# Moving part of the FFN weight hi/lo split from the Vector engine to ScalarE negation plus an accumulating GpSimd DMA

A Trainium2 kernel in raw Bass, reviewed for correctness before it was run.

## The reference

~~~python
import math
import jax, jax.numpy as jnp
from jax import lax
import numpy as np
D_MODEL = 2048
BATCH = 1
SEQ = 256
DEPTH = 1
PLE_DIM = 256
D_FF = 5632
EPS = 1e-6
MLA_HEADS = 8
QK_NOPE = 128
QK_ROPE = 64
QK_HEAD = QK_NOPE + QK_ROPE
V_HEAD = 128
Q_LORA = 512
KV_LORA = 256
ROPE_BASE = 10000.0
Q_BLOCK = 128
MLA_OUT = MLA_HEADS * V_HEAD
MLA_IN = Q_LORA + KV_LORA + QK_ROPE
RWKV_HEAD = 64
RWKV_HEADS = 16
RWKV_DIM = RWKV_HEADS * RWKV_HEAD
DECAY_LORA = 64
AAA_LORA = 64
GATE_LORA = 128
GN_EPS = 64e-5
RWKV_IN = 3 * RWKV_DIM + DECAY_LORA + AAA_LORA + GATE_LORA
D_MIX = MLA_OUT + RWKV_DIM
D_IN = MLA_IN + RWKV_IN
kernel_name = "hymba_mla_rwkv7_macaron_ple"
def rmsnorm(x, g, eps=EPS):
    xf = x.astype(jnp.float32)
    y = xf * lax.rsqrt(jnp.mean(xf * xf, axis=-1, keepdims=True) + eps)
    return (y * g.astype(jnp.float32)).astype(x.dtype)
def swiglu(h, w_gate, w_up, w_down):
    return (jax.nn.silu(h @ w_gate) * (h @ w_up)) @ w_down
def rope_tables(seq_len, dtype):
    inv_freq = 1.0 / (ROPE_BASE ** (jnp.arange(0, QK_ROPE, 2, dtype=jnp.float32) / QK_ROPE))
    ang = jnp.arange(seq_len, dtype=jnp.float32)[:, None] * inv_freq[None, :]
    return jnp.cos(ang)[:, None, :].astype(dtype), jnp.sin(ang)[:, None, :].astype(dtype)
def apply_rope(x, cos, sin):
    x1, x2 = jnp.split(x, 2, axis=-1)
    return jnp.concatenate([x1 * cos - x2 * sin, x2 * cos + x1 * sin], axis=-1)
def mla_group(z_mla, q_a_norm, w_q_b, kv_a_norm, w_kv_b, q_norm, k_norm):
    B, S, _ = z_mla.shape
    q_lat = z_mla[..., :Q_LORA]
    kv_lat = z_mla[..., Q_LORA:Q_LORA + KV_LORA]
    k_pe = z_mla[..., Q_LORA + KV_LORA:]
    q = (rmsnorm(q_lat, q_a_norm) @ w_q_b).reshape(B, S, MLA_HEADS, QK_HEAD)
    kv = (rmsnorm(kv_lat, kv_a_norm) @ w_kv_b).reshape(B, S, MLA_HEADS, QK_NOPE + V_HEAD)
    k_nope, v = kv[..., :QK_NOPE], kv[..., QK_NOPE:]
    k_pe = jnp.broadcast_to(k_pe[:, :, None, :], (B, S, MLA_HEADS, QK_ROPE))
    k = jnp.concatenate([k_nope, k_pe], axis=-1)
    q = rmsnorm(q, q_norm)
    k = rmsnorm(k, k_norm)
    cos, sin = rope_tables(S, q.dtype)
    q = jnp.concatenate([q[..., :QK_NOPE], apply_rope(q[..., QK_NOPE:], cos, sin)], axis=-1)
    k = jnp.concatenate([k[..., :QK_NOPE], apply_rope(k[..., QK_NOPE:], cos, sin)], axis=-1)
    q = q * (1.0 / math.sqrt(QK_HEAD))
    n_blk = S // Q_BLOCK
    qb = q.reshape(B, n_blk, Q_BLOCK, MLA_HEADS, QK_HEAD).transpose(1, 0, 2, 3, 4)
    k_pos = jnp.arange(S)
    def attend(args):
        q_i, blk = args
        s = jnp.einsum('bqhd,bkhd->bhqk', q_i, k).astype(jnp.float32)
        q_pos = blk * Q_BLOCK + jnp.arange(Q_BLOCK)
        causal = k_pos[None, :] <= q_pos[:, None]
        s = jnp.where(causal[None, None], s, -1e30)
        pr = jax.nn.softmax(s, axis=-1).astype(v.dtype)
        return jnp.einsum('bhqk,bkhd->bqhd', pr, v)
    o = lax.map(attend, (qb, jnp.arange(n_blk)))
    return o.transpose(1, 0, 2, 3, 4).reshape(B, S, MLA_OUT)
def rwkv7_group(z_rwkv, mu_shift, w0, w_w2, a0, w_a2, w_g2, k_k, k_a, r_k, ln_x_w, ln_x_b):
    B, S, _ = z_rwkv.shape
    H, N = RWKV_HEADS, RWKV_HEAD
    prev = jnp.pad(z_rwkv, ((0, 0), (1, 0), (0, 0)))[:, :-1]
    zs = z_rwkv + (prev - z_rwkv) * mu_shift
    o1, o2, o3 = RWKV_DIM, 2 * RWKV_DIM, 3 * RWKV_DIM
    o4, o5 = o3 + DECAY_LORA, o3 + DECAY_LORA + AAA_LORA
    r, k, v = zs[..., :o1], zs[..., o1:o2], zs[..., o2:o3]
    w_lo, a_lo, g_lo = zs[..., o3:o4], zs[..., o4:o5], zs[..., o5:]
    w = -jax.nn.softplus(-(w0 + jnp.tanh(w_lo) @ w_w2)) - 0.5
    decay = jnp.exp(-jnp.exp(w.astype(jnp.float32)))
    a = jax.nn.sigmoid(a0 + a_lo @ w_a2)
    g = jax.nn.sigmoid(g_lo) @ w_g2
    kk = (k * k_k).reshape(B, S, H, N).astype(jnp.float32)
    kk = kk / jnp.maximum(jnp.sqrt(jnp.sum(kk * kk, axis=-1, keepdims=True)), 1e-12)
    k = k * (1.0 + (a - 1.0) * k_a)
    def heads(t):
        return t.reshape(B, S, H, N).astype(jnp.float32)
    r_h, k_h, v_h, a_h, w_h = heads(r), heads(k), heads(v), heads(a), heads(decay)
    def step(state, inp):
        r_t, w_t, k_t, v_t, kk_t, a_t = inp
        sa = jnp.einsum('bhvk,bhk->bhv', state, -kk_t)
        state = (state * w_t[:, :, None, :]
                 + sa[..., None] * (kk_t * a_t)[:, :, None, :]
                 + v_t[..., None] * k_t[:, :, None, :])
        return state, jnp.einsum('bhvk,bhk->bhv', state, r_t)
    seq_first = lambda t: jnp.swapaxes(t, 0, 1)
    init = jnp.zeros((B, H, N, N), jnp.float32)
    _, o = lax.scan(step, init, tuple(seq_first(t) for t in (r_h, w_h, k_h, v_h, kk, a_h)))
    o = seq_first(o)
    mu = jnp.mean(o, axis=-1, keepdims=True)
    var = jnp.mean(jnp.square(o - mu), axis=-1, keepdims=True)
    o = (o - mu) * lax.rsqrt(var + GN_EPS)
    o = o * ln_x_w.reshape(H, N).astype(jnp.float32) + ln_x_b.reshape(H, N).astype(jnp.float32)
    bonus = jnp.sum(r_h * k_h * r_k.astype(jnp.float32), axis=-1, keepdims=True) * v_h
    o = (o + bonus).reshape(B, S, RWKV_DIM).astype(z_rwkv.dtype)
    return o * g
def setup_inputs(seed: int = 0) -> dict:
    key = jax.random.key(seed)
    ks = jax.random.split(key, 40)
    f32 = jnp.float32
    def dense(k, shape, fan_in, scale=1.0):
        return jax.random.normal(k, shape, f32) * (scale * fan_in ** -0.5)
    def gain(k, n):
        return 1.0 + 0.02 * jax.random.normal(k, (DEPTH, n), f32)
    L = DEPTH
    return {
        "x": jax.random.normal(ks[0], (BATCH, SEQ, D_MODEL), f32),
        "p": jax.random.normal(ks[1], (DEPTH, BATCH, SEQ, PLE_DIM), f32),
        "norm_ffn1": gain(ks[2], D_MODEL),
        "w1_gate": dense(ks[3], (L, D_MODEL, D_FF), D_MODEL),
        "w1_up": dense(ks[4], (L, D_MODEL, D_FF), D_MODEL),
        "w1_down": dense(ks[5], (L, D_FF, D_MODEL), D_FF),
        "norm_mix": gain(ks[6], D_MODEL),
        "w_in": dense(ks[7], (L, D_MODEL, D_IN), D_MODEL),
        "q_a_norm": gain(ks[8], Q_LORA),
        "w_q_b": dense(ks[9], (L, Q_LORA, MLA_HEADS * QK_HEAD), Q_LORA),
        "kv_a_norm": gain(ks[10], KV_LORA),
        "w_kv_b": dense(ks[11], (L, KV_LORA, MLA_HEADS * (QK_NOPE + V_HEAD)), KV_LORA),
        "q_norm": gain(ks[12], QK_HEAD),
        "k_norm": gain(ks[13], QK_HEAD),
        "mu_shift": jax.random.uniform(ks[14], (L, RWKV_IN), f32),
        "w0": jax.random.normal(ks[15], (L, RWKV_DIM), f32),
        "w_w2": dense(ks[16], (L, DECAY_LORA, RWKV_DIM), DECAY_LORA, 0.5),
        "a0": 0.1 * jax.random.normal(ks[17], (L, RWKV_DIM), f32),
        "w_a2": dense(ks[18], (L, AAA_LORA, RWKV_DIM), AAA_LORA),
        "w_g2": dense(ks[19], (L, GATE_LORA, RWKV_DIM), GATE_LORA),
        "k_k": 0.85 + 0.05 * jax.random.normal(ks[20], (L, RWKV_DIM), f32),
        "k_a": 1.0 + 0.05 * jax.random.normal(ks[21], (L, RWKV_DIM), f32),
        "r_k": 0.1 * jax.random.normal(ks[22], (L, RWKV_HEADS, RWKV_HEAD), f32),
        "ln_x_w": gain(ks[23], RWKV_DIM),
        "ln_x_b": 0.02 * jax.random.normal(ks[24], (L, RWKV_DIM), f32),
        "w_out": dense(ks[25], (L, D_MIX, D_MODEL), D_MIX),
        "norm_ffn2": gain(ks[26], D_MODEL),
        "w2_gate": dense(ks[27], (L, D_MODEL, D_FF), D_MODEL),
        "w2_up": dense(ks[28], (L, D_MODEL, D_FF), D_MODEL),
        "w2_down": dense(ks[29], (L, D_FF, D_MODEL), D_FF),
        "norm_ple": gain(ks[30], D_MODEL),
        "w_ple_gate": dense(ks[31], (L, D_MODEL, D_MODEL), D_MODEL),
        "w_ple_proj": dense(ks[32], (L, PLE_DIM, D_MODEL), PLE_DIM),
    }
def reference(x, p, norm_ffn1, w1_gate, w1_up, w1_down, norm_mix, w_in, q_a_norm, w_q_b,
              kv_a_norm, w_kv_b, q_norm, k_norm, mu_shift, w0, w_w2, a0, w_a2, w_g2, k_k, k_a,
              r_k, ln_x_w, ln_x_b, w_out, norm_ffn2, w2_gate, w2_up, w2_down, norm_ple,
              w_ple_gate, w_ple_proj):
    for i in range(DEPTH):
        x = x + 0.5 * swiglu(rmsnorm(x, norm_ffn1[i]), w1_gate[i], w1_up[i], w1_down[i])
        h = rmsnorm(x, norm_mix[i])
        z = h @ w_in[i]
        o_mla = mla_group(z[..., :MLA_IN], q_a_norm[i], w_q_b[i], kv_a_norm[i], w_kv_b[i],
                          q_norm[i], k_norm[i])
        o_rwkv = rwkv7_group(z[..., MLA_IN:], mu_shift[i], w0[i], w_w2[i], a0[i], w_a2[i],
                             w_g2[i], k_k[i], k_a[i], r_k[i], ln_x_w[i], ln_x_b[i])
        x = x + jnp.concatenate([o_mla, o_rwkv], axis=-1) @ w_out[i]
        x = x + 0.5 * swiglu(rmsnorm(x, norm_ffn2[i]), w2_gate[i], w2_up[i], w2_down[i])
        gate = jax.nn.sigmoid(rmsnorm(x, norm_ple[i]) @ w_ple_gate[i])
        x = x + gate * (p[i] @ w_ple_proj[i])
    return x
_drawn_inputs = setup_inputs
def setup_inputs(seed=0):
    import zlib
    import numpy as np
    out = dict(_drawn_inputs(seed))
    spreads = {}
    factors = {'norm_ffn1': 6.032,
     'norm_mix': 4.043,
     'q_a_norm': 8.0,
     'kv_a_norm': 8.0,
     'q_norm': 8.0,
     'k_norm': 8.0,
     'w_w2': 2.943,
     'a0': 3.825,
     'k_k': 200.0,
     'k_a': 2.87,
     'ln_x_w': 64.0,
     'ln_x_b': 64.0,
     'norm_ffn2': 22.234,
     'norm_ple': 200.0,
     'w_ple_gate': 31.088,
     'p': 8.0,
     'w_ple_proj': 8.0}
    for name, (base, spread) in spreads.items():
        noise = np.random.default_rng([zlib.crc32(name.encode()), seed]).standard_normal(out[name].shape)
        drawn = base * np.exp(spread * noise) if base else spread * noise
        out[name] = __import__('jax').numpy.asarray(drawn.astype(out[name].dtype))
    for name, factor in factors.items():
        out[name] = (out[name] * factor).astype(out[name].dtype)
    return out
~~~

## The kernel before

This version passed the check below.

Parts that the change does not touch are left out, as marked.

~~~python
from collections import namedtuple
from contextlib import ExitStack
import numpy as np
import concourse.bass as bass
from concourse import mybir
F32 = mybir.dt.float32
F32R = mybir.dt.float32r
U32 = mybir.dt.uint32
ALU = mybir.AluOpType
ACT = mybir.ActivationFunctionType
X_AXIS = mybir.AxisListType.X
P = 128
SEQ, D, FF, PLE = 256, 2048, 5632, 256
TT = SEQ // P
KD = D // P
HEADS, NOPE, ROPE, VH = 8, 128, 64, 128
QK = NOPE + ROPE
HALF = ROPE // 2
Q_LORA, KV_LORA = 512, 256
MLA_IN = Q_LORA + KV_LORA + ROPE
RH, RN = 16, 64
RD = RH * RN
LORA = 64 + 64 + 128
RWKV_IN = 3 * RD + LORA
D_IN = MLA_IN + RWKV_IN
EPS, GN_EPS = 1e-6, 64e-5
CHUNK = 64
NCHUNK = SEQ // CHUNK
COLS = 512
BLK = 2048
NFF = FF // COLS
FKT = COLS // P
RAW, WHI, WLO = 3, 3, 2
FFN_BLOCKS = 12 * NFF
FFN1 = 0
WIN = FFN1 + FFN_BLOCKS
WIN_CHUNKS = [(0, Q_LORA), (Q_LORA, KV_LORA + ROPE), (MLA_IN + 3 * RD, LORA)] + \
             [(MLA_IN + COLS * j, COLS) for j in (0, 2, 4, 1, 3, 5)]
NEARLY = 3
QB = WIN + 4 * NEARLY
KVB = QB + HEADS * QK // COLS
WIN2 = KVB + 2
LATE = 4 * (len(WIN_CHUNKS) - NEARLY)
WOUT = WIN2 + LATE
PROJ = WOUT + 16
FFN2 = PROJ + 2
GATE = FFN2 + FFN_BLOCKS
BLOCKS = GATE + 16
def win_block(ci):
    return WIN + 4 * ci if ci < NEARLY else WIN2 + 4 * (ci - NEARLY)
def block_width(n):
    if WIN <= n < QB:
        return 4 * WIN_CHUNKS[(n - WIN) // 4][1]
    return BLK
LEVELS = (1, 2, 4, 8, 16, 32)
Front = namedtuple("Front", "aa sigw pin pinv pex kk bb k2 tmn")
def constant_table():
    s, t = np.arange(P)[:, None], np.arange(P)[None, :]
    same = (s // CHUNK) == (t // CHUNK)
    cs, ct = s % CHUNK, np.arange(CHUNK)[None, :]
    rate = -np.exp(-0.5)
    parts = {
        "ident": s == t,
        "cum_in": rate / 2 * (same & (s <= t)),
        "cum_ex": rate / 2 * (same & (s < t)),
        "cum_all": rate / 2 * ((s // CHUNK) == np.arange(2)[None, :]),
# ... lines 67 to 90 left out
def hybrid_layer(nc, table, w, out):
    where = constant_table()[1]
    ctx = ExitStack()
    with ctx:
# ... lines 95 to 115 left out
        HT = base[0]
# ... lines 117 to 123 left out
        gate_step = sb("gate_step", [P, 3])
        R0 = base[0]
        def const(name):
            a, n = where[name]
            return con[:, a:a + n]
        def phase():
            base[0] = R0
        silu_g = sb("silu_g", [P, TT, COLS])
        h = sb("h", [P, TT, COLS])
        scratch = sb("scratch", [P, D])
        gain_rows = sb("gain_rows", [70, P])
        p_in = sb("p_in", [P, TT, PLE])
        proj = sb("proj", [P, TT, D])
        gate_s = sb("gate_s", [P, 2, TT, COLS])
        last_hT_hi = sb("last_hT_hi", [P, FKT, SEQ], F32R)
        last_hT_lo = sb("last_hT_lo", [P, FKT, SEQ], F32R)
        phase()
        lora_t = sb("lora_t", [P, 3, SEQ])
        q = sb("q", [P, TT, HEADS * QK])
        kv = sb("kv", [P, TT, HEADS * (NOPE + VH)])
        ZM0 = base[0]
        zm = sb("zm", [P, TT, MLA_IN])
        sc0 = sb("sc0", [P, 4, P], at=ZM0)
        sc1 = sb("sc1", [P, 4, SEQ], at=ZM0 + 2048)
        krg = sb("krg", [P, TT, ROPE])
        gqk = sb("gqk", [P, 2, QK])
        ssq = sb("ssq", [P, 3, TT, HEADS])
        mx = sb("mx", [P, 2, 4])
        den = sb("den", [P, 2, 4])
        KR0 = base[0]
        kr = sb("kr", [P, TT, HEADS, ROPE])
        zl = sb("zl", [P, TT, LORA], at=KR0)
        pl = sb("pl", [P, TT, LORA], at=KR0 + 2048)
        T0 = base[0]
        qT = sb("qT", [P, 4, SEQ])
        kT = sb("kT", [P, 4, SEQ])
# ... lines 160 to 164 left out
        PT = [sb("PT0", [P, 4, P], at=T0 + 4096), sb("PT1", [P, 4, P], at=T0 + 6144), sb("PT2", [P, 4, P], at=ZM0)]
# ... lines 166 to 170 left out
        B_ = sb("B_", [P, TT, 256])
        Kd = sb("Kd", [P, TT, 256])
        R_ = sb("R_", [P, TT, 256])
# ... lines 174 to 177 left out
        ART = sb("ART", [P, 2, TT, 2, P])
        BT = sb("BT", [P, 2, SEQ])
        KT = sb("KT", [P, 2, SEQ])
        X = sb("X", [P, 8, CHUNK], at=HT)
        Q = sb("Q", [P, 8, CHUNK], at=HT + 2048)
        pvst = sb("pvst", [P, TT, COLS], at=HT + 4096)
        XT = sb("XT", [P, 8, CHUNK])
        AB0 = base[0]
        AB = sb("AB", [P, 8, 2 * CHUNK])
        AK = sb("AK", [P, 8, 2 * CHUNK])
        Y = sb("Y", [P, 8, RN])
        W1T = sb("W1T", [P, 2, TT, P])
        U = sb("U", [P, TT, 256])
        S = sb("S", [P, 2, RN])
        SP = sb("SP", [P, 2, RN])
# ... lines 193 to 214 left out
        gg_third = sb("gg_third", [P, TT, 256])
        assert base[0] + 9 * 2048 <= WHI0 + 4 * BLK * (WHI + WLO)
        later_front = front_buffers(base[0], "")
        def out_gate(r):
            return (gg[:, 0, :, :], gg[:, 1, :, :], gg_third[:, :, :])[r % 3]
        def fr(r):
            return later_front if r else first_front
        ZZ, GC, WL = (zz_a, zz_b), (gc_a, gc_b), (wl3_a, wl3_b)
        z_dram = nc.dram_tensor("z_scratch", [SEQ + 1, RWKV_IN], F32, kind="Internal").ap()
        PS = ctx.enter_context(nc.psum_tensor("PS", [P, 8, COLS], F32))
        ident = const("ident")
        def sem(name):
            return ctx.enter_context(nc.semaphore(name))
        gain_loaded, ident_loaded, gains_loaded, con_loaded = map(
            sem, ("gain_loaded", "ident_loaded", "gains_loaded", "con_loaded"))
        x_loaded = [sem(f"x_loaded{q}") for q in range(4)]
        first_hi_ready, first_lo_ready, table_loaded = map(sem, ("first_hi_ready", "first_lo_ready", "table_loaded"))
        raw_loaded = [sem(f"raw_loaded{k}") for k in range(RAW)]
        hi_ready, lo_ready, block_used = map(sem, ("hi_ready", "lo_ready", "block_used"))
        gains_turned, banks_read = sem("gains_turned"), sem("banks_read")
        xT_turned, xT_hi_ready, xT_ready = map(sem, ("xT_turned", "xT_hi_ready", "xT_ready"))
        squares, var_ready, rstd_ready = sem("squares"), sem("var_ready"), sem("rstd_ready")
        qk_var, qk_rstd = sem("qk_var"), sem("qk_rstd")
        silu_ready, h_ready, h_turned, hT_hi_ready, hT_ready = map(
            sem, ("silu_ready", "h_ready", "h_turned", "hT_hi_ready", "hT_ready"))
        vec, pool_chain, zero_row = sem("vec"), sem("pool_chain"), sem("zero_row")
        z_evac, lora_stored, zero_stored = sem("z_evac"), sem("lora_stored"), sem("zero_stored")
        z_stored, z_shifted = sem("z_stored"), sem("z_shifted")
        lora_loaded, gqk_loaded = sem("lora_loaded"), sem("gqk_loaded")
        lora_mixed, lora_curved, lora_turned, lora_ready = map(sem, ("lora_mixed", "lora_curved", "lora_turned", "lora_ready"))
        lat_squares, lat_turned, lat_hi, lat_ready = map(sem, ("lat_squares", "lat_turned", "lat_hi", "lat_ready"))
        q_evac, kv_evac, q_squares, k_squares = map(sem, ("q_evac", "kv_evac", "q_squares", "k_squares"))
        q_roped, k_gained, k_scaled, qk_turned, qT_ready, kT_ready = map(
            sem, ("q_roped", "k_gained", "k_scaled", "qk_turned", "qT_ready", "kT_ready"))
        scored, neg_max, exps, probs_ready, probs_turned = map(
# ... lines 250 to 258 left out
        kk_scaled, kk_squared, out_squared = map(sem, ("kk_scaled", "kk_squared", "out_squared"))
        ab_done, ak_done, ab_ready, ak_ready = map(sem, ("ab_done", "ak_done", "ab_ready", "ak_ready"))
        xinit, inv_q, inv_qs, inv_x = map(sem, ("xinit", "inv_q", "inv_qs", "inv_x"))
        low_ready, up_ready = sem("low_ready"), sem("up_ready")
        y_done, y_ready, w1_done, w1_ready, w2_done, w2_ready = map(
            sem, ("y_done", "y_ready", "w1_done", "w1_ready", "w2_done", "w2_ready"))
        ws_done, u_ready, rs_done, rs_copied, ds_done, s_ready, ou_done, ou_read = map(
            sem, ("ws_done", "u_ready", "rs_done", "rs_copied", "ds_done", "s_ready", "ou_done", "ou_read"))
        o_ready, o_turned = sem("o_ready"), sem("o_turned")
        proj_evac, p_loaded, p_turned, p_hi, p_ready, gate_ready, y_added, stored, first_tile_done = map(
            sem, ("proj_evac", "p_loaded", "p_turned", "p_hi", "p_ready", "gate_ready", "y_added", "stored", "first_tile_done"))
        block = ctx.enter_context(nc.Block())
        def f32(t):
            return t.bitcast(F32)
        READ_FFN1, READ_OUT, READ_FFN2 = 2, 2 + 4 * NFF, 6 + 4 * NFF
        def load_block(sp, n, src, it=0):
            kt, c = src.shape[1], src.shape[2]
            if n >= RAW:
                sp.wait_ge(lo_ready, n - RAW + 1 + 12 * it)
            sp.dma_start(raw[:, n % RAW, 0:kt * c].rearrange("p (k c) -> p k c", k=kt), src).then_inc(
                raw_loaded[n % RAW], 16)
        def split_hi(act, n, it=0):
            if n >= BLOCKS:
                return
            wd = block_width(n)
            act.wait_ge(raw_loaded[n % RAW], 16 * (n // RAW + 1) + 64 * it)
            if n >= WHI:
                act.wait_ge(block_used, n - WHI + 1 + 12 * it)
            nc.scalar.activation(whi[:, n % WHI, 0:wd], raw[:, n % RAW, 0:wd], ACT.Copy).then_inc(hi_ready, 1)
        def split_lo(dve, n, it=0):
            if n >= BLOCKS:
                return
            wd = block_width(n)
            dve.wait_ge(hi_ready, n + 1 + 12 * it)
            if n >= WLO:
                dve.wait_ge(block_used, n - WLO + 1 + 12 * it)
            nc.vector.tensor_tensor(wlo[:, n % WLO, 0:wd], raw[:, n % RAW, 0:wd], f32(whi[:, n % WHI, 0:wd]),
                                    ALU.subtract).then_inc(lo_ready, 1)
        def products(pe, n, hi, lo, kts, banks, cols, first, last, it=0):
            pe.wait_ge(lo_ready, n + 1 + 12 * it)
            wd = cols * len(banks)
            for j, kt in enumerate(kts):
                for t in range(TT):
                    for g in range(len(banks)):
                        acc = PS[:, banks[g][t], 0:cols]
                        c = slice(j * wd + g * cols, j * wd + (g + 1) * cols)
                        st, en = first and j == 0, last and j == len(kts) - 1
                        a, b = hi[:, kt, t * P:(t + 1) * P], lo[:, kt, t * P:(t + 1) * P]
                        nc.tensor.matmul(acc, a, whi[:, n % WHI, c], start=st, stop=False)
                        nc.tensor.matmul(acc, a, wlo[:, n % WLO, c], start=False, stop=False)
                        ins = nc.tensor.matmul(acc, b, whi[:, n % WHI, c], start=False, stop=en)
            ins.then_inc(block_used, 1)
        def turn_bank(k, u):
            return 4 + u if k == 2 and u < 2 else 2 + (u % 6 if k == 0 else u % 2)
        def turn_x(pe, k, units):
            for u in units:
                if k == 0 and u % 2 == 0:
                    pe.wait_ge(x_loaded[u // 2], 16)
                if k and u % 2 == 0:
                    pe.wait_ge(banks_read, (READ_FFN1 + 4 * NFF, READ_FFN2, READ_FFN2 + 4 * NFF)[k - 1] - 3 + u // 2)
                if u >= {0: 6, 2: 4}.get(k, 2):
                    pe.wait_ge(xT_ready, 8 * k + u - (1 if k else 5))
                for j in range(2):
                    for t in range(TT):
                        ins = nc.tensor.transpose(PS[:, turn_bank(k, u), j * SEQ + t * P:j * SEQ + (t + 1) * P],
# ... lines 324 to 347 left out
        def h_turn(pe, f, i, it=0, b=6):
            pe.wait_ge(h_ready, NFF * f + i + 1 + it)
            if b == 6:
                pe.wait_ge(banks_read, (READ_FFN1, READ_FFN2)[f] + 4 * i + 4 * it)
# ... lines 352 to 355 left out
            ins.then_inc(h_turned, 1)
        def down(pe, f, n, i, it=0, last=False, turn_next=False):
            h_hi, h_lo = (last_hT_hi, last_hT_lo) if last else (hT_hi, hT_lo)
            for j in range(4):
                if turn_next and j == 2:
                    h_turn(pe, f, i + 1, b=0)
                if j == 0:
                    pe.wait_ge(hT_ready, NFF * f + i + 1 + it)
                if j >= 2 or last:
                    pe.wait_ge(banks_read, (READ_FFN1, READ_FFN2)[f] + 4 * i + j - 1 + 4 * it)
# ... lines 366 to 368 left out
        def first_products(pe):
            for j in range(FKT):
                pe.wait_ge(first_lo_ready if j < FKT // 2 else lo_ready, 1)
                for t in range(TT):
                    acc, c = PS[:, t, :], slice(j * COLS, (j + 1) * COLS)
# ... lines 374 to 376 left out
                    ins = nc.tensor.matmul(acc, b, whi[:, 0, c], start=False, stop=False)
            ins.then_inc(block_used, 1)
        def pe_columns(pe, f, n, i, it=0, turn_next=False):
            pe.wait_ge(silu_ready, NFF * f + i + 1 + it)
            for s in range(4):
                products(pe, n + s, xT_hi, xT_lo, range(4 * s, 4 * s + 4), [(0, 1)], COLS, s == 0, s == 3, it)
# ... lines 383 to 407 left out
        def silu(act, f, B, it=0):
            act.wait_ge(block_used, B + 4 + 12 * it)
            for t in range(TT):
                ins = nc.scalar.activation(silu_g[:, t, :], PS[:, t, :], ACT.Silu, scale=rstd[:, 4 * f + t:4 * f + t + 1])
            ins.then_inc(silu_ready, 1)
        def hT_part_hi(act, f, i, it=0, dst=None, b=6):
            act.wait_ge(h_turned, NFF * f + i + 1 + it)
            nc.scalar.activation((dst or hT_hi)[:, :, :].rearrange("p (b j) s -> p b (j s)", b=2), PS[:, b:b + 2, :],
                                 ACT.Copy).then_inc(hT_hi_ready, 1)
        def act_start(act):
# ... lines 418 to 420 left out
            for c, done in ((slice(0, BLK // 2), first_hi_ready), (slice(BLK // 2, BLK), hi_ready)):
                nc.scalar.activation(whi[:, 0, c], raw[:, 0, c], ACT.Copy).then_inc(done, 1)
            for s in range(1, 4):
                xT_parts_hi(act, 0, (2 * s, 2 * s + 1))
# ... lines 425 to 457 left out
        def hidden(dve, f, n, i, it=0):
            dve.wait_ge(silu_ready, NFF * f + i + 1 + it)
            dve.wait_ge(block_used, n + 12 * it)
            for t in range(TT):
                ins = nc.vector.scalar_tensor_tensor(h[:, t, :], PS[:, 2 + t, :], rstd[:, 4 * f + t:4 * f + t + 1],
                                                     silu_g[:, t, :], ALU.mult, ALU.mult)
            ins.then_inc(h_ready, 1)
        def hT_part_lo(dve, f, i, it=0, dst=None, hi=None, b=6):
            dve.wait_ge(hT_hi_ready, NFF * f + i + 1 + it)
            nc.vector.tensor_tensor((dst or hT_lo)[:, :, :].rearrange("p (b j) s -> p b (j s)", b=2), PS[:, b:b + 2, :],
                                    f32((hi or hT_hi)[:, :, :]).rearrange("p (b j) s -> p b (j s)", b=2),
                                    ALU.subtract).then_inc(hT_ready, 1)
        def update_x(dve, n, j, factor, it=0):
            dve.wait_ge(block_used, n + 1 + 12 * it)
            b = 4 + 2 * (j % 2)
            for t in range(TT):
# ... lines 474 to 476 left out
        def dve_start(dve):
            xT_parts_lo(dve, 0, (0, 1))
            for c, begun, done in ((slice(0, BLK // 2), first_hi_ready, first_lo_ready), (slice(BLK // 2, BLK), hi_ready, lo_ready)):
                dve.wait_ge(begun, 1)
                nc.vector.tensor_tensor(wlo[:, 0, c], raw[:, 0, c], f32(whi[:, 0, c]), ALU.subtract).then_inc(done, 1)
            for s in range(1, 4):
                xT_parts_lo(dve, 0, (2 * s, 2 * s + 1))
# ... lines 484 to 528 left out
        NCH = len(WIN_CHUNKS)
        CHUNK_BANKS = [(4, 5), (6, 7)]
# ... lines 531 to 612 left out
        def z_out(act, ci):
            act.wait_ge(block_used, win_block(ci) + 4)
            cols = WIN_CHUNKS[ci][1]
            if ci > NEARLY:
# ... lines 617 to 622 left out
        def act_w_in(act):
# ... lines 624 to 655 left out
            for j in range(3):
                act.wait_ge(block_used, QB + j + 1)
                for t in range(TT):
                    ins = nc.scalar.activation(q[:, t, j * COLS:(j + 1) * COLS], PS[:, CHUNK_BANKS[(NEARLY + j) % 2][t], :],
# ... lines 660 to 662 left out
            for half in range(2):
                act.wait_ge(block_used, KVB + half + 1)
                for g in range(2):
                    for t in range(TT):
# ... lines 667 to 718 left out
        def factor(dve, col, n, per_dim):
            nc.vector.tensor_scalar(rstd[:, col:col + n], sums[:, col:col + n], 1.0 / per_dim, EPS, ALU.mult, ALU.add).then_inc(
                var_ready, 1)
        def power(ins_out, exponent, done):
            nc.gpsimd.tensor_tensor(ins_out, ins_out, const(exponent).broadcast_to([P, ins_out.shape[1]]), ALU.pow).then_inc(done, 1)
        def rope(dve, v, heads):
# ... lines 725 to 730 left out
            link(dve, nc.vector.tensor_tensor(v1, r[0], r[1], ALU.subtract))
            nc.vector.tensor_tensor(v2, r[2], r[3], ALU.add).then_inc(q_roped if heads > 1 else k_gained, 1)
        def dve_w_in(dve, front, with_decay):
            xT_parts_lo(dve, 1, (4, 5))
# ... lines 735 to 757 left out
            for n in range(QB, WIN2):
                split_lo(dve, n + 1)
                if n == KVB:
# ... lines 761 to 763 left out
                    link(dve, nc.vector.tensor_tensor(pl[:, :, :], pl[:, :, :], mul[:, :].unsqueeze(1).broadcast_to([P, TT, LORA]), ALU.mult))
                    nc.vector.tensor_tensor(zl[:, :, :], zl[:, :, :], pl[:, :, :], ALU.add).then_inc(lora_mixed, 1)
            for b in range(LATE):
                if b < LATE - 1:
                    split_lo(dve, WIN2 + b + 1)
                if b == 1:
                    dve.wait_ge(block_used, WIN2)
                    nc.vector.memset(qrT[64:128, :, :], 0.0)
                    nc.vector.memset(krT[64:128, :, :], 0.0)
# ... lines 773 to 897 left out
        def act_heads_hi(act):
            act.wait_ge(block_used, WOUT)
            act.wait_ge(ho_ready, 2)
            for it in range(2):
# ... lines 902 to 906 left out
        def dve_k(dve):
# ... lines 908 to 912 left out
            link(dve, nc.vector.tensor_tensor(ssq[:, 1, :, :], ssq[:, 1, :, :], ssq[:, 2, :, 0:1].broadcast_to([P, TT, HEADS]), ALU.add))
            nc.vector.tensor_scalar(ssq[:, 1, :, :], ssq[:, 1, :, :], 1.0 / QK, EPS, ALU.mult, ALU.add).then_inc(qk_var, 1)
            link(dve, nc.vector.tensor_tensor(krg[:, :, :], kpe, gqk[:, 1, NOPE:QK].unsqueeze(1).broadcast_to([P, TT, ROPE]), ALU.mult))
            link(dve, nc.vector.tensor_tensor(gqk[:, 1, 0:NOPE], gqk[:, 1, 0:NOPE], gqk[:, 0, 0:NOPE], ALU.mult))
# ... lines 917 to 919 left out
        def dve_q(dve):
            dve.wait_ge(q_squares, 2 * HEADS)
            nc.vector.tensor_scalar(ssq[:, 0, :, :], ssq[:, 0, :, :], 1.0 / QK, EPS, ALU.mult, ALU.add).then_inc(qk_var, 1)
            qr = q4[:, :, :, NOPE:QK]
            link(dve, nc.vector.tensor_tensor(qr, qr, gqk[:, 0, NOPE:QK].unsqueeze(1).unsqueeze(1).broadcast_to([P, TT, HEADS, ROPE]), ALU.mult))
# ... lines 925 to 940 left out
        GROUPS = RH // 4
# ... lines 942 to 946 left out
        def pool_mix(pool, ci):
# ... lines 948 to 952 left out
            pool.wait_ge(z_evac, ci + 1)
            pool.dma_start(pvst[1:P, :, :], zst[0:P - 1, :, :]).then_inc(z_shifted, 16)
            pool.dma_start(pvst[0:1, 1, :], zst[P - 1:P, 0, :]).then_inc(z_shifted, 16)
            pool.wait_ge(z_shifted, 48 * (k + 1))
            pool_tt(pool, pvst[:, :, :], pvst[:, :, :], zst[:, :, :], ALU.subtract)
            pool_tt(pool, pvst[:, :, :], pvst[:, :, :], muz[:, :].unsqueeze(1).broadcast_to([P, TT, COLS]), ALU.mult)
            pool_tt(pool, zst[:, :, :], zst[:, :, :], pvst[:, :, :], ALU.add)
            pool.dma_start(z_dram[1:SEQ + 1, c:c + COLS].rearrange("(t p) c -> p t c", p=P), zst[:, :, :]).then_inc(z_stored, 16)
        def pool_aux(pool):
            pool.wait_ge(con_loaded, 16)
            nc.gpsimd.memset(zeros[:, :], 0.0).then_inc(zero_row, 1)
            pool.wait_ge(zero_row, 1)
            pool.dma_start(z_dram[0, :].rearrange("(p c) -> p c", p=P), zeros[:, :]).then_inc(zero_stored, 16)
            pool.wait_ge(var_ready, 1)
            power(rstd[:, 0:2], "minus_half", rstd_ready)
            pool.wait_ge(var_ready, 2)
            power(rstd[:, 2:4], "minus_half", rstd_ready)
            pool.dma_start(mul[:, :], w["mu_shift"][3 * RD:].unsqueeze(0).broadcast_to([P, LORA])).then_inc(lora_loaded, 16)
            pool.dma_start(gqk[:, 0, :], w["q_norm"].unsqueeze(0).broadcast_to([P, QK])).then_inc(gqk_loaded, 16)
            pool.dma_start(gqk[:, 1, :], w["k_norm"].unsqueeze(0).broadcast_to([P, QK])).then_inc(gqk_loaded, 16)
            for k in range(2):
                pool.wait_ge(var_ready, 3 + k)
                power(rstd[:, 8 + 2 * k:10 + 2 * k], "minus_half", rstd_ready)
            pool.wait_ge(z_evac, 3)
            pool.dma_start(z_dram[1:SEQ + 1, 3 * RD:].rearrange("(t p) c -> p t c", p=P), zl[:, :, :]).then_inc(lora_stored, 16)
            pool.wait_ge(lora_stored, 16)
            pool.wait_ge(zero_stored, 16)
            pool.dma_start(pl[:, :, :], z_dram[0:SEQ, 3 * RD:].rearrange("(t p) c -> p t c", p=P)).then_inc(lora_loaded, 16)
            for k in range(2):
                pool.wait_ge(qk_var, k + 1)
                power(ssq[:, 1 - k, :, :].rearrange("p t h -> p (t h)"), "minus_half", qk_rstd)
            pool.wait_ge(lora_mixed, 1)
            pool.wait_ge(block_used, QB + 3)
            for ci in range(NEARLY, NCH):
                pool_mix(pool, ci)
# ... lines 988 to 1036 left out
        def loaded(r):
            return (group_loaded[r % 2], LOADS * ((r + 1) // 2)) if r else (first_loaded, LOADS)
        def z_loads(engine, r):
            for k in range(3):
                c = bass.ds(256 * r + k * RD, 256)
                engine.dma_start(ZZ[r % 2][:, :, k, :], z_dram[1:SEQ + 1, c].rearrange("(t p) c -> p t c", p=P)).then_inc(
                    loaded(r)[0], 16)
        def gate_loads(engine, r):
            gc, wl3 = GC[r % 2], WL[r % 2]
            cols = bass.ds(256 * r, 256)
            for k, (m, b) in enumerate((("w_w2", "w0"), ("w_a2", "a0"))):
                engine.dma_start(wl3[0:64, k, :], w[m][:, cols]).then_inc(loaded(r)[0], 16)
                engine.dma_start(wl3[64:65, k, :], w[b][cols].unsqueeze(0)).then_inc(loaded(r)[0], 16)
            engine.dma_start(wl3[:, 2, :], w["w_g2"][:, cols]).then_inc(loaded(r)[0], 16)
            for k, name in enumerate(("k_k", "k_a", "r_k")):
                v = w[name] if name != "r_k" else w[name].rearrange("h n -> (h n)")
                engine.dma_start(gc[:, k, :], v[cols].unsqueeze(0).broadcast_to([P, 256])).then_inc(loaded(r)[0], 16)
        def norm_loads(sp, r):
            for k, name in enumerate(("ln_x_w", "ln_x_b")):
                sp.dma_start(lnc[:, k, :], w[name][bass.ds(256 * r, 256)].unsqueeze(0).broadcast_to([P, 256])).then_inc(norm_loaded, 16)
        def sp_rwkv(sp):
            sp.wait_ge(block_used, WOUT)
            sp.wait_ge(z_stored, 48)
            z_loads(sp, 1)
# ... lines 1061 to 1075 left out
        LOADS = 16 * (3 + 5 + 3)
        INV = LEVELS[1:]
        EARLY, LATER = (0, 1), (2, 3, 4)
# ... lines 1079 to 1082 left out
        HALF_BANKS = ((6, 4), (7, 5))
        GATE_PARTS = 5
# ... lines 1085 to 1119 left out
        TURN_BANKS, READ_BANKS = (3, 0, 3, 2), (1, 2)
# ... lines 1121 to 1286 left out
        def act_gates(act, r, part):
            act.wait_ge(lora_out, GATE_PARTS * r + part + 1)
            one, two = PS[:, gate_bank(r, 0), :], PS[:, gate_bank(r, 1), :]
            if part == 0:
                for src, dst in ((one, fr(r).sigw), (two, fr(r).aa)):
                    nc.scalar.activation(dst[:, :, :], tiles(src), ACT.Tanh, scale=0.5).then_inc(gates_ready, 1)
            elif part == 1:
                nc.scalar.activation(fr(r).pinv[:, :, :], tiles(one), ACT.Exp, bias=const("half_from_inv"), scale=-1.0).then_inc(exps_ready, 1)
                nc.scalar.activation(fr(r).pin[:, :, :], tiles(one), ACT.Exp, bias=const("from_in")).then_inc(exps_ready, 1)
            elif part == 2:
# ... lines 1297 to 1349 left out
        def act_state(act, r, nxt):
            for t in range(TT):
                act.wait_ge(w2_done, 2 * r + t + 1)
                nc.scalar.activation(U[:, t, :], PS[:, 6 + t, 0:256], ACT.Copy, scale=-1.0).then_inc(w2_ready, 1)
            act.wait_ge(w1_done, r + 1)
            nc.scalar.activation(W1T[:, :, :, :].rearrange("p a t (c n) -> p c (a t) n", c=2),
# ... lines 1356 to 1393 left out
        def dve_rwkv(dve):
# ... lines 1395 to 1464 left out
            def flip(dst, src, a, b):
                return v.transpose(dst[:, a:b, :].rearrange("p s c -> p (s c)"), src[:, a:b, :].rearrange("p s c -> p (s c)"))
            def inverse(r, levels, nxt, before, heads=False):
                for n in levels:
                    l, last = INV[n], n == len(INV) - 1
# ... lines 1470 to 1525 left out
            def add_inner(r, t):
                dve.wait_ge(rs_copied, 3 * r + t + 1)
                dve.wait_ge(ou_done, 2 * r + t + 1)
                tokens = half(1) if t == 0 else slice(0, P)
                v.tensor_tensor(oo[tokens, t, :], oo[tokens, t, :], PS[tokens, 6 + t, 0:256], ALU.add).then_inc(ou_read, 1)
            def out_centre(r):
                dve.wait_ge(ou_read, 2 * r + 2)
# ... lines 1533 to 1537 left out
            def out_spread(r):
# ... lines 1539 to 1543 left out
                chain(v.reduce_sum(hsg[:, 1, :], by_head(tmp[:, :, :]), axis=X_AXIS))
                v.tensor_scalar(hsg[:, 1, :], hsg[:, 1, :], 1.0 / RN, GN_EPS, ALU.mult, ALU.add).then_inc(out_var, 1)
            def out_last(r):
                dve.wait_ge(norm_used, r + 1)
# ... lines 1548 to 1556 left out
            dve_w_in(dve, front, with_decay)
            dve.wait_ge(block_used, QB + 3)
            chain(v.memset(Q[:, :, :], 0.0))
            reads_out(0)
            scores(0)
            inverse(0, EARLY, None, None, True)
            for it in range(GROUPS):
                nxt = it + 1 if it < GROUPS - 1 else None
                inverse(it, LATER, nxt, None)
                state(it, nxt)
                if nxt is not None:
                    reads_out(nxt)
                add_inner(it, 0)
                add_inner(it, 1)
                if nxt is not None:
                    scores(nxt)
                    out_centre(it)
                    inverse(nxt, EARLY, None, it)
            out_centre(GROUPS - 1)
            out_spread(GROUPS - 1)
            out_last(GROUPS - 1)
            split_lo(dve, WOUT + 2)
            out_lo(GROUPS - 1)
        LAST_PIECES = [(0, slice(D - COLS, D)), (1, slice(D - COLS, D - COLS // 2)), (1, slice(D - COLS // 2, D))]
        def cols_of(name, c, n, k0, k1):
            return w[name].rearrange("(k p) n -> p k n", p=P)[:, k0:k1, c:c + n]
        def last_products(pe):
            n = GATE + 15
            pe.wait_ge(lo_ready, n + 1)
            for t in range(TT):
                for j in range(4):
                    acc, c = PS[:, CHUNK_BANKS[1][t], :], slice(j * COLS, (j + 1) * COLS)
                    a, b = xT_hi[:, 12 + j, t * P:(t + 1) * P], xT_lo[:, 12 + j, t * P:(t + 1) * P]
                    nc.tensor.matmul(acc, a, whi[:, n % WHI, c], start=False, stop=False)
                    nc.tensor.matmul(acc, a, wlo[:, n % WLO, c], start=False, stop=False)
                    ins = nc.tensor.matmul(acc, b, whi[:, n % WHI, c], start=False, stop=j == 3)
                ins.then_inc((first_tile_done, block_used)[t], 1)
        @block.sync
        def _(sp):
            sp.dma_start(ident, table[:, 0:P]).then_inc(ident_loaded, 16)
            sp.dma_start(gain_rows[0:16, :], w["norm_ffn1"].rearrange("(k p) -> k p", p=P)).then_inc(gain_loaded, 16)
            def load_x(q):
                c = slice(q * COLS, (q + 1) * COLS)
                sp.dma_start(x[:, :, c], w["x"].rearrange("(t p) c -> p t c", p=P)[:, :, c]).then_inc(x_loaded[q], 16)
            load_x(0)
            def ffn_loads(B, g, u, d):
                def up_or_gate(name, n, c, it=0):
                    for s in range(4):
                        if n == FFN1 and s:
                            load_x(s)
                        load_block(sp, n + s, w[name].rearrange("(k p) n -> p k n", p=P)[:, 4 * s:4 * s + 4, c], it)
# ... lines 1608 to 1645 left out
            for k, (t, c) in enumerate(LAST_PIECES):
                sp.wait_ge(y_added, 4 + k)
                sp.dma_start(out[t * P:(t + 1) * P, c], x[:, t, c]).then_inc(stored, 16)
            sp.wait_ge(stored, 16 * (3 + len(LAST_PIECES)))
        @block.gpsimd
        def _(pool):
            for k, (name, n) in enumerate((("norm_mix", 16), ("norm_ffn2", 16), ("norm_ple", 16),
                                           ("q_a_norm", 4), ("kv_a_norm", 2))):
                a = (16, 32, 48, 64, 68)[k]
                pool.dma_start(gain_rows[a:a + n, :], w[name].rearrange("(k p) -> k p", p=P)).then_inc(gains_loaded, 16)
            pool.wait_ge(x_loaded[3], 16)
            pool.dma_start(con[:, P:], table[:, P:]).then_inc(con_loaded, 16)
            pool_aux(pool)
            pool.wait_ge(heads_out, 2 + GROUPS)
            pool.dma_start(p_in[:, :, :], w["p"].rearrange("(t p) c -> p t c", p=P)).then_inc(p_loaded, 16)
            for k in range(2):
                pool.wait_ge(var_ready, 5 + k)
                power(rstd[:, 4 + 2 * k:6 + 2 * k], "minus_half", rstd_ready)
        @block.tensor
        def _(pe):
            pe.wait_ge(ident_loaded, 16)
            pe.wait_ge(gain_loaded, 16)
            nc.tensor.transpose(PS[:, 7, 0:16], gain_rows[0:16, :], ident[0:16, 0:16]).then_inc(gains_turned, 1)
            pe_ffn(pe, 0, FFN1)
            pe_w_in(pe)
            pe_rwkv(pe)
            pe.wait_ge(heads_out, 2 + GROUPS)
            for n in range(3, 16):
                if n in (8, 12):
                    pe.wait_ge(banks_read, READ_OUT + n // 4 - 1)
                w_out_block(pe, n)
                if n == 14:
                    pe.wait_ge(banks_read, READ_OUT + 3)
                    turn_x(pe, 2, range(2))
# ... lines 1680 to 1692 left out
            for j in range(4):
                if j >= 2:
                    pe.wait_ge(gate_ready, j - 1)
                for s in range(4):
                    if j == 0:
                        if s == 0:
                            pe.wait_ge(banks_read, READ_FFN2 + 4 * NFF - 1)
                        pe.wait_ge(xT_ready, 24 + 2 * s + 2)
                    if (j, s) == (1, 0):
                        pe.wait_ge(banks_read, READ_FFN2 + 4 * NFF)
                    if (j, s) == (3, 3):
                        last_products(pe)
# ... lines 1705 to 1709 left out
        def _(act):
# ... lines 1711 to 1714 left out
            for s in range(1, 16):
                split_hi(act, WOUT + s + 2)
                if s == 8:
                    act.wait_ge(p_turned, 1)
                    nc.scalar.activation(hT_hi[:, 0:2, :], PS[:, 0, :].rearrange("p (k s) -> p k s", k=2), ACT.Copy).then_inc(p_hi, 1)
            act.wait_ge(block_used, WOUT + 16)
            xT_parts_hi(act, 2, range(2))
            for half in range(2):
                split_hi(act, PROJ + half + 2)
                act.wait_ge(block_used, PROJ + half + 1)
                for g in range(2):
                    for t in range(TT):
# ... lines 1727 to 1730 left out
            def gate_out(j):
                act.wait_ge(block_used, GATE + 4 * j + 4)
                if j >= 2:
                    act.wait_ge(y_added, j - 1)
# ... lines 1735 to 1749 left out
            for t, c in LAST_PIECES:
                act.wait_ge((first_tile_done, block_used)[t], (1, GATE + 16)[t])
                nc.scalar.activation(gate_s[:, 1, t, c.start - D + COLS:c.stop - D + COLS],
                                     PS[:, CHUNK_BANKS[1][t], c.start - D + COLS:c.stop - D + COLS],
                                     ACT.Sigmoid, scale=rstd[:, 6 + t:7 + t]).then_inc(gate_ready, 1)
        @block.vector
        def _(dve):
# ... lines 1757 to 1774 left out
            def add_y(j):
                dve.wait_ge(gate_ready, j + 1)
                c = slice(j * COLS, (j + 1) * COLS)
                link(dve, nc.vector.tensor_tensor(gate_s[:, j % 2, :, :], gate_s[:, j % 2, :, :], proj[:, :, c], ALU.mult))
                nc.vector.tensor_tensor(x[:, :, c], x[:, :, c], gate_s[:, j % 2, :, :], ALU.add).then_inc(y_added, 1)
            for s in range(16):
                split_lo(dve, GATE + s + 1)
# ... lines 1782 to 1788 left out
            for k, (t, c) in enumerate(LAST_PIECES):
                dve.wait_ge(gate_ready, 4 + k)
                g = gate_s[:, 1, t, c.start - D + COLS:c.stop - D + COLS]
                link(dve, nc.vector.tensor_tensor(g, g, proj[:, t, c], ALU.mult))
                nc.vector.tensor_tensor(x[:, t, c], x[:, t, c], g, ALU.add).then_inc(y_added, 1)
NAMES = ["x", "p", "norm_ffn1", "w1_gate", "w1_up", "w1_down", "norm_mix", "w_in", "q_a_norm", "w_q_b", "kv_a_norm",
         "w_kv_b", "q_norm", "k_norm", "mu_shift", "w0", "w_w2", "a0", "w_a2", "w_g2", "k_k", "k_a", "r_k", "ln_x_w",
         "ln_x_b", "w_out", "norm_ffn2", "w2_gate", "w2_up", "w2_down", "norm_ple", "w_ple_gate", "w_ple_proj"]
def kernel(**inputs):
# ... lines 1798 to 1801 left out
    for name in NAMES:
# ... lines 1803 to 1805 left out
        w[name] = nc.dram_tensor(f"in_{name}", a.shape, F32, kind="ExternalInput").ap()
    table = constant_table()[0]
    arrays["in_table"] = table
    t = nc.dram_tensor("in_table", table.shape, F32, kind="ExternalInput").ap()
    out = nc.dram_tensor("out_x", (SEQ, D), F32, kind="ExternalOutput").ap()
# ... lines 1811 to 1814 left out
~~~

## The change

The kernel splits each fp32 weight block into a float32r high part and a low remainder, and VectorE computes every remainder. This change takes two of every twelve FFN blocks off VectorE. ScalarE writes the negated high part into a new `added_lo` buffer, and a GpSimd DMA accumulates the raw block onto it, which leaves raw minus high. New per-slot semaphores and recounted `lo_ready` waits tell the loader and TensorE which path produced each block.

~~~diff
--- before.py
+++ after.py
@@ -47,8 +47,18 @@
 GATE = FFN2 + FFN_BLOCKS
 BLOCKS = GATE + 16
 def win_block(ci):
     return WIN + 4 * ci if ci < NEARLY else WIN2 + 4 * (ci - NEARLY)
+ADDED = (9, 11)
+def added_slot(n):
+    for base in (FFN1, FFN2):
+        if 8 <= n - base < FFN_BLOCKS - 4 and (n - base - 8) % 12 in ADDED:
+            return ADDED.index((n - base - 8) % 12)
+    return None
+def added_before(n, k):
+    return sum(added_slot(m) == k for m in range(n))
+def lo_count(n):
+    return n - added_before(n, 0) - added_before(n, 1)
 def block_width(n):
     if WIN <= n < QB:
         return 4 * WIN_CHUNKS[(n - WIN) // 4][1]
     return BLK
@@ -136,8 +146,9 @@
         proj = sb("proj", [P, TT, D])
         gate_s = sb("gate_s", [P, 2, TT, COLS])
         last_hT_hi = sb("last_hT_hi", [P, FKT, SEQ], F32R)
         last_hT_lo = sb("last_hT_lo", [P, FKT, SEQ], F32R)
+        added_lo = sb("added_lo", [P, 2, BLK], F32R)
         phase()
         lora_t = sb("lora_t", [P, 3, SEQ])
         q = sb("q", [P, TT, HEADS * QK])
         kv = sb("kv", [P, TT, HEADS * (NOPE + VH)])
@@ -230,8 +241,9 @@
         x_loaded = [sem(f"x_loaded{q}") for q in range(4)]
         first_hi_ready, first_lo_ready, table_loaded = map(sem, ("first_hi_ready", "first_lo_ready", "table_loaded"))
         raw_loaded = [sem(f"raw_loaded{k}") for k in range(RAW)]
         hi_ready, lo_ready, block_used = map(sem, ("hi_ready", "lo_ready", "block_used"))
+        neg_ready, lo_added = [sem(f"neg_ready{k}") for k in range(2)], [sem(f"lo_added{k}") for k in range(2)]
         gains_turned, banks_read = sem("gains_turned"), sem("banks_read")
         xT_turned, xT_hi_ready, xT_ready = map(sem, ("xT_turned", "xT_hi_ready", "xT_ready"))
         squares, var_ready, rstd_ready = sem("squares"), sem("var_ready"), sem("rstd_ready")
         qk_var, qk_rstd = sem("qk_var"), sem("qk_rstd")
@@ -270,12 +282,20 @@
         block = ctx.enter_context(nc.Block())
         def f32(t):
             return t.bitcast(F32)
         READ_FFN1, READ_OUT, READ_FFN2 = 2, 2 + 4 * NFF, 6 + 4 * NFF
+        def wait_lo(engine, n, it=0):
+            k = added_slot(n)
+            if k is None:
+                engine.wait_ge(lo_ready, lo_count(n + 1) + (12 - len(ADDED)) * it)
+            else:
+                engine.wait_ge(lo_added[k], 16 * added_before(n + 1, k) + 16 * it)
+        def lo_of(n):
+            return wlo[:, n % WLO, :] if added_slot(n) is None else added_lo[:, added_slot(n), :]
         def load_block(sp, n, src, it=0):
             kt, c = src.shape[1], src.shape[2]
             if n >= RAW:
-                sp.wait_ge(lo_ready, n - RAW + 1 + 12 * it)
+                wait_lo(sp, n - RAW, it)
             sp.dma_start(raw[:, n % RAW, 0:kt * c].rearrange("p (k c) -> p k c", k=kt), src).then_inc(
                 raw_loaded[n % RAW], 16)
         def split_hi(act, n, it=0):
             if n >= BLOCKS:
@@ -284,19 +304,35 @@
             act.wait_ge(raw_loaded[n % RAW], 16 * (n // RAW + 1) + 64 * it)
             if n >= WHI:
                 act.wait_ge(block_used, n - WHI + 1 + 12 * it)
             nc.scalar.activation(whi[:, n % WHI, 0:wd], raw[:, n % RAW, 0:wd], ACT.Copy).then_inc(hi_ready, 1)
+            k = added_slot(n)
+            if k is not None:
+                if added_before(n, k):
+                    act.wait_ge(block_used, n - 12 + 1 + 12 * it)
+                nc.scalar.activation(added_lo[:, k, :], raw[:, n % RAW, :], ACT.Copy, scale=-1.0).then_inc(neg_ready[k], 1)
+        def add_lo(pool, n, it=0):
+            k = added_slot(n)
+            pool.wait_ge(neg_ready[k], added_before(n + 1, k) + it)
+            pool.dma_start(f32(added_lo[:, k, :]), raw[:, n % RAW, :], accum_op=ALU.add).then_inc(lo_added[k], 16)
+        def pool_ffn(pool, B):
+            with pool.Fori(0, NFF - 2) as it:
+                for s in ADDED:
+                    add_lo(pool, B + 8 + s, it)
+            for s in ADDED:
+                add_lo(pool, B + FFN_BLOCKS - 16 + s)
         def split_lo(dve, n, it=0):
-            if n >= BLOCKS:
+            if n >= BLOCKS or added_slot(n) is not None:
                 return
             wd = block_width(n)
             dve.wait_ge(hi_ready, n + 1 + 12 * it)
             if n >= WLO:
                 dve.wait_ge(block_used, n - WLO + 1 + 12 * it)
             nc.vector.tensor_tensor(wlo[:, n % WLO, 0:wd], raw[:, n % RAW, 0:wd], f32(whi[:, n % WHI, 0:wd]),
                                     ALU.subtract).then_inc(lo_ready, 1)
         def products(pe, n, hi, lo, kts, banks, cols, first, last, it=0):
-            pe.wait_ge(lo_ready, n + 1 + 12 * it)
+            wait_lo(pe, n, it)
+            lo_part = lo_of(n)
             wd = cols * len(banks)
             for j, kt in enumerate(kts):
                 for t in range(TT):
                     for g in range(len(banks)):
@@ -304,9 +340,9 @@
                         c = slice(j * wd + g * cols, j * wd + (g + 1) * cols)
                         st, en = first and j == 0, last and j == len(kts) - 1
                         a, b = hi[:, kt, t * P:(t + 1) * P], lo[:, kt, t * P:(t + 1) * P]
                         nc.tensor.matmul(acc, a, whi[:, n % WHI, c], start=st, stop=False)
-                        nc.tensor.matmul(acc, a, wlo[:, n % WLO, c], start=False, stop=False)
+                        nc.tensor.matmul(acc, a, lo_part[:, c], start=False, stop=False)
                         ins = nc.tensor.matmul(acc, b, whi[:, n % WHI, c], start=False, stop=en)
             ins.then_inc(block_used, 1)
         def turn_bank(k, u):
             return 4 + u if k == 2 and u < 2 else 2 + (u % 6 if k == 0 else u % 2)
@@ -964,8 +1000,9 @@
             pool.wait_ge(zero_row, 1)
             pool.dma_start(z_dram[0, :].rearrange("(p c) -> p c", p=P), zeros[:, :]).then_inc(zero_stored, 16)
             pool.wait_ge(var_ready, 1)
             power(rstd[:, 0:2], "minus_half", rstd_ready)
+            pool_ffn(pool, FFN1)
             pool.wait_ge(var_ready, 2)
             power(rstd[:, 2:4], "minus_half", rstd_ready)
             pool.dma_start(mul[:, :], w["mu_shift"][3 * RD:].unsqueeze(0).broadcast_to([P, LORA])).then_inc(lora_loaded, 16)
             pool.dma_start(gqk[:, 0, :], w["q_norm"].unsqueeze(0).broadcast_to([P, QK])).then_inc(gqk_loaded, 16)
@@ -1581,9 +1618,9 @@
         def cols_of(name, c, n, k0, k1):
             return w[name].rearrange("(k p) n -> p k n", p=P)[:, k0:k1, c:c + n]
         def last_products(pe):
             n = GATE + 15
-            pe.wait_ge(lo_ready, n + 1)
+            wait_lo(pe, n)
             for t in range(TT):
                 for j in range(4):
                     acc, c = PS[:, CHUNK_BANKS[1][t], :], slice(j * COLS, (j + 1) * COLS)
                     a, b = xT_hi[:, 12 + j, t * P:(t + 1) * P], xT_lo[:, 12 + j, t * P:(t + 1) * P]
@@ -1660,8 +1697,10 @@
             pool.dma_start(p_in[:, :, :], w["p"].rearrange("(t p) c -> p t c", p=P)).then_inc(p_loaded, 16)
             for k in range(2):
                 pool.wait_ge(var_ready, 5 + k)
                 power(rstd[:, 4 + 2 * k:6 + 2 * k], "minus_half", rstd_ready)
+                if k == 0:
+                    pool_ffn(pool, FFN2)
         @block.tensor
         def _(pe):
             pe.wait_ge(ident_loaded, 16)
             pe.wait_ge(gain_loaded, 16)
~~~

## The check

The check is the build for the chip, then a run in the instruction-level simulator with its race detector on. The run must end, and the outputs must be finite and agree with the reference within bounds. The ways it can end:

A. it passes
B. a data race: two accesses to the same memory (SBUF, PSUM or DRAM) that nothing orders, a PSUM bank conflict among them
C. a semaphore race: a wait that different increments can meet, or an increment or clear that is not ordered with a wait and can change what the wait sees
D. deadlock or hang: instructions wait on each other for ever, whether the build finds the cycle, the simulator stops, or the run times out
E. NaN or inf turns up in an output or on the way
F. wrong values: finite, but they differ from the reference by more than the check allows
G. a read of memory that was never written or still holds another tile's data, or an access out of bounds
H. the build refuses the kernel: no space, an operand or instruction that the hardware rules do not allow, or a check of the builder such as low-precision accumulation
I. the chip stops the program with an error

## The review, before the run

**Numbering.** With NFF = 11 each FFN has 132 blocks: 8 in front, ten trips of 12, then 4. In FFN1 the added blocks are 17, 19, 29, 31 and so on. FFN2 starts at 191. Twelve is a multiple of RAW, WHI and WLO, so ring slots repeat on every trip.

**Raw ring (least trusted).** `load_block` now calls `wait_lo(sp, n - RAW, it)`. `added_slot` is evaluated in Python on the trip-0 number, and `it` only adds a constant. This is sound only if block n-3 has the same class on every trip.

The SP loop is not shown. `pool_ffn`, the `B + 8` bound and the two prologue columns suggest that its body starts at n = B+8. Its first three waits then name B+5, B+6 and B+7. `8 <= n - base` makes all three ordinary blocks, yet (5-8)%12 = 9 and (7-8)%12 = 11. From trip 1 the real blocks behind B+5 and B+7 are therefore added ones. For FFN1, trip 1:

- Load 20 must wait until block 17 is added. It waits for `lo_ready` >= lo_count(6)+10 = 16. Load 19 has already waited for lo_count(17) = 17, so nothing holds load 20.
- Load 21 must wait for block 18, which is count 18. It waits for 7+10 = 17.
- Load 22 must wait until block 19 is added. It waits for 8+10 = 18, which is only block 18.

Load 20 thus writes `raw[:, 2, :]` once block 16's remainder is done. ScalarE's two reads of block 17 and the accumulating DMA's read of the same slot are not ordered before it. The old formula `n - RAW + 1 + 12 * it` was uniform and had no such seam.

The same hole leaves loads 17 and 20 unordered on `raw_loaded[2]`, so a semaphore complaint is the near alternative. The memory write precedes its increment, so a data race is the likelier first report. An SP loop that peels its first trip would close this.

**`added_lo` reuse.** ScalarE's explicit wait is under `if added_before(n, k)`. For n = 17 that is 0, so the FFN1 loop body has no such wait on any trip. It is covered by `block_used` >= n - WHI + 1 + 12*it in the same `split_hi`, which is stronger than n - 11. Safe.

**DMA add.** Pool waits for `neg_ready[k]` >= added_before(n+1,k)+it, and ScalarE has already waited for the raw load. One semaphore per slot and one DMA in flight per slot give 16 per trip against `16 * it`. Nine loop trips plus `B + FFN_BLOCKS - 16 + s` make ten. Safe.

**TensorE.** Its loop blocks run from B+8 to B+19, so classes are stable. For n = 18 the count is 18, and for n = 30 it is 31-3 = 28 = 18+10. On an added block the high part is covered through `neg_ready`, because ScalarE's negation follows its high copy in order. Safe.

**VectorE and ScalarE lookahead** reaches past B+19 but not below B+8. `lo_ready` gains 10 per trip, matching `12 - len(ADDED)`. The wlo wait on `block_used` is unchanged. Safe.

**Deadlock.** `pool_ffn` sits between the rstd power that FFN needs and the later `var_ready` wait, in both FFNs. The suspect waits are too weak, not too strong.

**Operands.** The Trainium skill's DMA page allows accumulation only from GpSimd, and it is issued there. `f32(added_lo...)` matches raw's dtype, so there is no cast. Rows are 2048 fp32. A build rule that a float32r matmul operand must come from a rounding producer is a residual risk.

**Space.** `added_lo` adds 16 KiB after about 50 KiB of phase-0 buffers. It probably fits, but the hidden layout prevents proof.

**Numerics.** Copy with scale -1 rounds symmetrically, and raw-hi is exact in fp32 with few bits left. Safe.

Chances: A 13%, B 52%, C 14%, D 4%, E 1%, F 4%, G 2%, H 9%, I 1%.

Forecast: B.

## The result

The version failed with a data race.

~~~text
RaceCondition: Single-core race (core 0)
WRITE(raw_49) without proper synchronization with prior op READ(raw_49) which is Activation instruction #44, but this WRITE is only synchronized with Activation instructions through #42. The current op is SDMA packets on HWDGE queue of SP (qSPDynamicHW) engines 0,1,2,3,4,5,6,7,8,9,10,11,12,13,14,15 (#26 on engine 0).
Prior Instruction I-6929 : ACT Activation out=[dt.float32r@added_lo_72_set:[[4096, 128], [1, 2048]]] in=[dt.float32@raw_49_set+4096:[[6144, 128], [1, 2048]], 0, -1, 0] func=ActivationFunctionType.Copy  update:S[neg_ready0]++1
Current Instruction I-194 :  SP DMACopy out=[dt.float32@raw_49_set+4096:[[6144, 128], [512, 4], [1, 512]], R64[SP_bcreg0_lo:SP_bcreg0_hi]] in=[dt.float32@in_w1_gate_set:R[SP_tmp_192][[5632, 128], [720896, 4], [1, 512]], R64[SP_bcreg0_lo:SP_bcreg0_hi]] queue=qSPDynamicHW mode=Copy oob_is_err=True cce_op=AluOpType.bypass single_packet=False ant_dge_precooked=True  update:S[raw_loaded2]+=16
~~~

## The repair

A later version passed the same check. Against the failing version:

~~~diff
--- before.py
+++ after.py
@@ -42,19 +42,19 @@
 WIN2 = KVB + 2
 LATE = 4 * (len(WIN_CHUNKS) - NEARLY)
 WOUT = WIN2 + LATE
 PROJ = WOUT + 16
 FFN2 = PROJ + 2
 GATE = FFN2 + FFN_BLOCKS
 BLOCKS = GATE + 16
 def win_block(ci):
     return WIN + 4 * ci if ci < NEARLY else WIN2 + 4 * (ci - NEARLY)
-ADDED = (9, 11)
+ADDED = (2, 8)
 def added_slot(n):
     for base in (FFN1, FFN2):
         if 8 <= n - base < FFN_BLOCKS - 4 and (n - base - 8) % 12 in ADDED:
             return ADDED.index((n - base - 8) % 12)
     return None
 def added_before(n, k):
     return sum(added_slot(m) == k for m in range(n))
 def lo_count(n):
     return n - added_before(n, 0) - added_before(n, 1)
@@ -304,28 +304,26 @@
             act.wait_ge(raw_loaded[n % RAW], 16 * (n // RAW + 1) + 64 * it)
             if n >= WHI:
                 act.wait_ge(block_used, n - WHI + 1 + 12 * it)
             nc.scalar.activation(whi[:, n % WHI, 0:wd], raw[:, n % RAW, 0:wd], ACT.Copy).then_inc(hi_ready, 1)
             k = added_slot(n)
             if k is not None:
                 if added_before(n, k):
                     act.wait_ge(block_used, n - 12 + 1 + 12 * it)
                 nc.scalar.activation(added_lo[:, k, :], raw[:, n % RAW, :], ACT.Copy, scale=-1.0).then_inc(neg_ready[k], 1)
-        def add_lo(pool, n, it=0):
+        def add_lo(pool, n):
             k = added_slot(n)
-            pool.wait_ge(neg_ready[k], added_before(n + 1, k) + it)
+            pool.wait_ge(neg_ready[k], added_before(n + 1, k))
             pool.dma_start(f32(added_lo[:, k, :]), raw[:, n % RAW, :], accum_op=ALU.add).then_inc(lo_added[k], 16)
         def pool_ffn(pool, B):
-            with pool.Fori(0, NFF - 2) as it:
-                for s in ADDED:
-                    add_lo(pool, B + 8 + s, it)
-            for s in ADDED:
-                add_lo(pool, B + FFN_BLOCKS - 16 + s)
+            for n in range(B, B + FFN_BLOCKS):
+                if added_slot(n) is not None:
+                    add_lo(pool, n)
         def split_lo(dve, n, it=0):
             if n >= BLOCKS or added_slot(n) is not None:
                 return
             wd = block_width(n)
             dve.wait_ge(hi_ready, n + 1 + 12 * it)
             if n >= WLO:
                 dve.wait_ge(block_used, n - WLO + 1 + 12 * it)
             nc.vector.tensor_tensor(wlo[:, n % WLO, 0:wd], raw[:, n % RAW, 0:wd], f32(whi[:, n % WHI, 0:wd]),
                                     ALU.subtract).then_inc(lo_ready, 1)
~~~

## Which parts matter

Each of these was run through the same check:

- only the part of the repair at lines 51 to 51 (from `ADDED = (9, 11)`) of the failing version: passed the check
- only the part of the repair at lines 313 to 322 (from `def add_lo(pool, n, it=0):`) of the failing version: failed with a data race, as before

## Why

**Fault.** `added_slot(n)` decides in Python, once, which semaphore a wait uses. Inside the FFN loop a block is written with its trip-0 number, and `it` only adds a constant. The wait in `load_block`, `wait_lo(sp, n - RAW, it)`, looks three blocks back. That look-back crosses the loop's seam, where with `ADDED = (9, 11)` the class of a block differs between trips.

Take the loop body as starting at n = B+8. Its first three loads name blocks B+5, B+6 and B+7. `8 <= n - base` makes all three ordinary on trip 0. On trip 1 the real blocks are 17, 18 and 19 in FFN1, and 17 and 19 are added blocks, with residues 9 and 11. Block 18 is ordinary, but load 21's wait for it is still one short: `lo_count(7)` + 10 = 17, where `lo_count(19)` = 18 is needed.

**Order of events in FFN1.**
- Load 19 waits for block 16, which is ordinary: `lo_count(17)` = 17. VectorE's remainder of block 16 had itself waited for ScalarE's high copy of block 16.
- Load 20 refills `raw[:, 2, :]`, which holds block 17. It should wait for `lo_added[0]` to reach 16. It waits instead for `lo_ready` >= `lo_count(6)` + 10 = 16, which load 19's wait already exceeds.
- SP is therefore ordered only behind ScalarE's high copy of block 16. ScalarE's high copy and negation of block 17, and the accumulating DMA, are not ordered before the refill.

The message fits. The prior read writes slot 0 of `added_lo`, updates `neg_ready0` and reads `raw_49_set+4096`, which is ring slot 2. The write is a register-addressed load of `in_w1_gate` into the same slot, updating `raw_loaded2`. Synchronisation reaches ScalarE #42 and the read is #44. That matches the high copy of 16 as #42, then the high copy of 17, then the negation. The six other printed SP DMAs (`ident`, `gain_rows`, four `load_x`) plus blocks 0 to 20 make 27, so block 20 is #26 counted from zero.

**Repair.** `ADDED = (2, 8)` is what removes the fault; alone it passed. Residues 9, 10 and 11 are now ordinary on every trip, so the trip-0 class holds at the seam. In trip 1:

| Load | Overwrites | Wait as emitted | Count needed |
|---|---|---|---|
| 20 | 17 | `lo_count(6)` + 10 = 16 | `lo_count(18)` = 16 |
| 21 | 18 | 17 | `lo_count(19)` = 17 |
| 22 | 19 | 18 | `lo_count(20)` = 18 |

The added blocks' slots are refilled by body loads 13 and 19. These name blocks 10 and 16, which are added on every trip, and so wait on `lo_added`. The ordering is restored, not hidden. FFN2 uses the same offsets and is cured in the same way.

Unrolling `pool_ffn` and dropping `it` from `add_lo` has nothing to do with this race. Alone it failed as before, and the `Fori` form passed once the residues were changed.

**Not settled.** The SP loop is among the lines left out, so B+8 as its start is inferred from `pool_ffn` and the numbers above. The ScalarE instruction count cannot be redone from the printed lines. One report is printed, so whether load 21's hole at block 18, load 22's at block 19, or the same seam in FFN2 would also be reported is not shown. Keeping (9, 11) and writing trip 0 outside the SP loop should also close this seam; not run.

## On a chip

It can do harm: nothing in the code stops SP from refilling the ring slot while ScalarE or the accumulating DMA still reads block 17, which would give a wrong high part or remainder and so wrong FFN values with no error. This rests on the code and on the Trainium skill's architecture overview, which says that engines run independently and that unsynchronised access to the same memory is a real hazard. No chip run is shown, and whether the timing hits is open.

## The review in hindsight

The review was right in letter, place and mechanism. The deciding step was to evaluate `added_slot` at the three look-back blocks of the first body loads: "`8 <= n - base` makes all three ordinary blocks, yet (5-8)%12 = 9 and (7-8)%12 = 11." It then compared `lo_count(6)+10` = 16 with load 19's wait of 17 and concluded that "nothing holds load 20". The tool named that pair: slot 2 of the ring, ScalarE's negation into `added_lo` slot 0, and an SP load.

Its choice of B over C was also borne out: the memory write was reported, not `raw_loaded2`.

The run with only `ADDED` changed, which kept the `Fori` loop and the `added_lo` buffer, also bears out, at the new residues and as far as this check goes, points it called safe or left as residual risks: space, the float32r operand, Pool's counts and ScalarE's reuse wait. No real flaw stands out.

## What to carry to other kernels

When a wait in a rolled loop chooses its semaphore from a block number in Python, the choice is fixed at trip 0 and the loop variable shifts only the threshold. Check every look-back that reaches before the first block of the body: that block must have the same class as its counterparts on later trips, and the count waited for must grow by exactly the loop's step between them (load 21's block had the right class and still a short count). Work out trip 1's first few waits with real numbers, since the steady middle of the body can be right while the seam is wrong. If a class of work moves to another engine, one way is to place it at residues that no look-back or look-ahead carries across the seam, and then to recheck class and count there.
